# A change to a kernel

A Trainium2 kernel in Tile. Each change is traced through the code before it is run; then its result is given, and at the end why.

## The inputs

From the reference program:

~~~python
D_MODEL = 1024
BATCH = 1
SEQ = 128
DEPTH = 1
DEC_BATCH = 1
DEC_SEQ = 512
PAST_LEN = 128
GRID_W = 64
EPS = 1e-6
CONV_W = 3
N_BRANCH = 4
D_A = 256
H_B = 4
DK_B = 64
DV_B = 64
DQK_B = H_B * DK_B
D_B = H_B * DV_B
HGRN_CHUNK = 32
H_C = 4
HD_C = 64
D_C = H_C * HD_C
NA_ROWS = 8
NA_COLS = 16
NA_QCB = NA_COLS
NA_KCB = 2 * NA_COLS
G_D = 4
D_D = 256
CHUNK_D = 128
D_FF = 2816
IN_SIZES = (D_A, D_A, D_A, DQK_B, DQK_B, DQK_B, D_B, D_B, D_C, D_C, D_C, D_D, D_D)
W_IN = sum(IN_SIZES)
IN_SPLITS = tuple(int(s) for s in np.cumsum(IN_SIZES)[:-1])
kernel_name = 'hybrid_gated_mixers_diffusion_step'
_drawn_inputs = setup_inputs
def setup_inputs(seed: int = 0) -> dict:
    key = jax.random.key(seed)
    ks = jax.random.split(key, 32)
    f32 = jnp.float32
    D = D_MODEL
    def nrm(i, shape, scale):
        return jax.random.normal(ks[i], shape, f32) * scale
    return {
        'x_prompt': nrm(0, (BATCH, SEQ, D), 1.0),
        'x_sample': nrm(1, (DEC_BATCH, DEC_SEQ, D), 1.0),
        'cache_k': nrm(2, (DEC_BATCH, DEPTH, H_C, PAST_LEN, HD_C), 1.0),
        'cache_v': nrm(3, (DEC_BATCH, DEPTH, H_C, PAST_LEN, HD_C), 1.0),
        'state_hgrn': nrm(4, (DEC_BATCH, DEPTH, 2, H_B, DK_B, DV_B), 0.5),
        'c': nrm(5, (DEC_BATCH, D), 1.0),
        'c_ctx': nrm(6, (D,), 1.0),
        'norm1_g': 1.0 + nrm(7, (DEPTH, D), 0.05),
        'norm2_g': 1.0 + nrm(8, (DEPTH, D), 0.05),
        'w_ada': nrm(9, (DEPTH, D, 6 * D), 0.5 * D ** -0.5),
        'b_ada': nrm(10, (DEPTH, 6 * D), 0.01),
        'w_in': nrm(11, (DEPTH, D, W_IN), D ** -0.5),
        'conv_a_w': nrm(12, (DEPTH, CONV_W, D_A), CONV_W ** -0.5),
        'conv_a_b': nrm(13, (DEPTH, D_A), 0.01),
        'hgrn_lb': nrm(14, (DEPTH, 2, DQK_B), 0.5),
        'hgrn_norm_g': 1.0 + nrm(15, (DEPTH, D_B), 0.05),
        'na_rpb': nrm(16, (DEPTH, H_C, 2 * NA_ROWS - 1, 2 * NA_COLS - 1), 0.1),
        'gmlp_norm_g': 1.0 + nrm(17, (DEPTH, D_D), 0.05),
        'gmlp_ws': nrm(18, (DEPTH, G_D, CHUNK_D, CHUNK_D), CHUNK_D ** -0.5),
        'gmlp_b': 1.0 + nrm(19, (DEPTH, G_D, CHUNK_D), 0.05),
        'w_br_a': nrm(20, (DEPTH, D_A, D), D_A ** -0.5),
        'w_br_b': nrm(21, (DEPTH, D_B, D), D_B ** -0.5),
        'w_br_c': nrm(22, (DEPTH, D_C, D), D_C ** -0.5),
        'w_br_d': nrm(23, (DEPTH, D_D, D), D_D ** -0.5),
        'w_gate': nrm(24, (DEPTH, D, N_BRANCH * D), D ** -0.5),
        'b_gate': nrm(25, (DEPTH, N_BRANCH * D), 0.01),
        'w_o': nrm(26, (DEPTH, D, D), D ** -0.5),
        'w_up': nrm(27, (DEPTH, D, 2 * D_FF), D ** -0.5),
        'ffn_conv_w': nrm(28, (DEPTH, CONV_W, 2 * D_FF), CONV_W ** -0.5),
        'ffn_conv_b': nrm(29, (DEPTH, 2 * D_FF), 0.01),
        'w_down': nrm(30, (DEPTH, D_FF, D), D_FF ** -0.5),
        'final_norm_g': 1.0 + nrm(31, (D,), 0.05),
    }
def setup_inputs(seed=0):
    import zlib
    import numpy as np
    out = dict(_drawn_inputs(seed))
    spreads = {}
    factors = {'cache_k': 5.01,
     'cache_v': 4.28,
     'state_hgrn': 8.0,
     'norm2_g': 3.999,
     'b_ada': 3.288,
     'conv_a_b': 47.643,
     'hgrn_norm_g': 8.0,
     'na_rpb': 64.0,
     'gmlp_norm_g': 6.602,
     'gmlp_b': 6.509,
     'b_gate': 8.0,
     'ffn_conv_b': 8.0}
    for name, (base, spread) in spreads.items():
        noise = np.random.default_rng([zlib.crc32(name.encode()), seed]).standard_normal(out[name].shape)
        drawn = base * np.exp(spread * noise) if base else spread * noise
        out[name] = __import__('jax').numpy.asarray(drawn.astype(out[name].dtype))
    for name, factor in factors.items():
        out[name] = (out[name] * factor).astype(out[name].dtype)
    return out
~~~

## The kernel

This version passes the check below. Parts that the changes do not touch are left out, as marked.

~~~python
from contextlib import ExitStack
import numpy as np
import concourse.bass as bass
import concourse.tile as tile
from concourse import mybir
from concourse._compat import with_exitstack
F32 = mybir.dt.float32
F32R = mybir.dt.float32r
U8 = mybir.dt.uint8
AF = mybir.ActivationFunctionType
ALU = mybir.AluOpType
AX = mybir.AxisListType
P = 128
HD = [4, 5, 2.1, 7, 2.2, 1.4, 1.5, 5, 2.0, 2, 11]
OUTS = 1
NPAIR = 22
# ... lines 17 to 22 stand in the diff
XE = ()
T = 640
TS = 512
HC = 320
D = 1024
EPS = 1e-6
DFF = 2816
NFF = DFF // P
OFF = dict(ax=0, ab=256, ac=512, q=768, ff=1024, fb=1280, i=1536, g=1792,
           cq=2048, ck=2304, cv=2560, du=2816, dv=3072)
SECTIONS = ["ff", "fb", "q", "i", "g", "dv", "du", "ck", "cq", "cv", "ac", "ax", "ab"]
C_C, C_BADA, C_N1, C_N2 = 0, 16, 64, 72
C_CAW, C_CAB, C_LB, C_HN, C_GN, C_BG = 80, 86, 88, 92, 94, 96
PREV = [(0, 320, 1), (320, 511, 321), (512, 639, 513)]
NEXT = [(1, 320, 0), (320, 512, 319), (513, 640, 512)]
@with_exitstack
def tile_step(ctx: ExitStack, tc: tile.TileContext, a: dict, outs: list, dbg=None):
    nc = tc.nc
    y_prompt, y_sample, o_ck, o_cv, o_st = outs
    PSUM = bass.MemoryType.PSUM
    const = ctx.enter_context(tc.tile_pool(name="const", bufs=1))
    big = ctx.enter_context(tc.tile_pool(name="big", bufs=1))
    wp = ctx.enter_context(tc.tile_pool(name="wp", bufs=3))
    rp = ctx.enter_context(tc.tile_pool(name="rp", bufs=3))
    gp = ctx.enter_context(tc.tile_pool(name="gp", bufs=4))
    dram = ctx.enter_context(tc.tile_pool(name="dram", bufs=1, space=bass.MemoryType.DRAM))
    sp = ctx.enter_context(tc.tile_pool(name="sp", bufs=2))
    psg = ctx.enter_context(tc.tile_pool(name="psg", bufs=2, space=PSUM))
# ... lines 51 to 70 left out
    def start(gen, delay=0.0, slack=1.0):
        jobs.append([now[0] + delay, gen, slack])
    def drain(done):
        busy[0] = True
        while not done():
            assert jobs
            for j in list(jobs):
                step(j)
            now[0] += 1.0
        busy[0] = False
    cnt = [0]
    def nm(s):
        cnt[0] += 1
        return f"{s}_{cnt[0]}"
    def region(tag, shape, dt=F32):
        return big.tile(shape, dt, tag=tag, name=nm(tag))
    def pm():
        return psm.tile([P, 512], F32, tag="m", name=nm("m"))
    def pg():
        return psg.tile([P, 2, 512], F32, tag="g", name=nm("g"))
# ... lines 91 to 100 left out
    ten, vec, pool, act, mm = nc.tensor, nc.vector, nc.gpsimd, nc.scalar.activation, nc.tensor.matmul
    ovec, opool, oact = Ordered(nc.vector), Ordered(nc.gpsimd), Ordered(nc.scalar).activation
    def dump(name, ap):
        if dbg is not None and name in dbg:
# ... lines 105 to 129 left out
    xreg0 = region("X0", [P, 2560])
    xreg1 = region("X1", [P, 2560])
    xreg2 = region("F", [P, 2560])
# ... lines 133 to 156 left out
    def ada_job(j, raw):
        m = pm()
        for k in range(8):
            g = k % 4
            mm(m[32 * g:32 * g + 32, 0:256], scv[:, k, :], raw[:, k, :],
               start=(k < 4), stop=(k >= 4), tile_position=(0, 32 * g))
        pe(1.0)
        ad = gp.tile([P, 256], F32, tag="gt", name=nm("ad"))
# ... lines 165 to 171 left out
        red = sp.tile([P, 2, 2], F32, tag="red", name=nm("red"))
# ... lines 173 to 179 left out
    growd = dram.tile([2, 16, P], F32, name="growd")
    def ada_cols(fs, tag, homes, gap):
        cr = region(tag, [P, 2, D])
# ... lines 183 to 192 left out
        for f in fs:
            load(f + 1)
            raw = raws.pop(f)
            junk = gp.tile([P, D], mybir.dt.bfloat16, tag="gt", name=nm("junk"))
            ar = sp.tile([P, 2], F32, tag="red", name=nm("ar"))
            for v in range(2):
                tc.keep_in_program_order(
                    vec.scalar_tensor_tensor(raw if v else junk, raw, 1.0, cr[:, v], ALU.mult, ALU.mult,
# ... lines 201 to 211 left out
            while "hgrn_out" in R and "hgrn_done" not in R:
                yield 1
        R["ada%d" % fs[-1]] = True
    def col_home(f):
        if f % 2 == 0:
            return region("H", [P, D])
        if "tots" not in R:
            return need("X0", "DX0", [P, 2560])[:, 1280:1280 + D]
        return need("A", "A2", [P, 2560])[:, 0:D]
    def gain_rows(i):
# ... lines 222 to 224 left out
        g = sp.tile([16, P], F32, tag="gr", name=nm("gr"), bufs=1)
        act(g, m[0:16, 0:P], AF.Copy)
        nc.sync.dma_start(growd[i], g)
    def gain_load(i, tag):
        g = region(tag, [P, 2, D])
# ... lines 230 to 237 left out
    def x_norm(t):
        junk = wp.tile([P, 2, 512], F32, tag="w", name=nm("junk"))
# ... lines 240 to 245 left out
        rstd(st1[:, 8 + t:9 + t], st1[:, t:t + 1], 1, 1.0 / D)
# ... lines 247 to 280 left out
    def wsplit(raw, w):
        n = 1
        act(w[0], raw, AF.Copy)
        vec.tensor_tensor(w[1], raw, w[0].bitcast(F32), ALU.subtract)
    def feat(src, kt=8):
        raw = rp.tile([P, kt, P], F32, tag="raw", name=nm("raw"))
        nc.sync.dma_start(raw, src)
        def prep(parts=False, tag=None):
            if tag is None:
                w = wp.tile([P, 2, kt, P], F32R, tag="w", name=nm("w"))
            else:
                w = region(tag, [P, 2, kt, P], F32R)
            act(w[:, 0], raw, AF.Copy)
            low = lambda: vec.tensor_tensor(w[:, 1], raw, w[:, 0].bitcast(F32), ALU.subtract)
# ... lines 295 to 299 left out
    def rows(src, nk, nc_, tag=None, dma=False):
        raw = rp.tile([P, nk, nc_], F32, tag="raw", name=nm("raw"))
        nc.sync.dma_start(raw, src)
        def prep():
            if tag is None:
                w = wp.tile([P, 2, nk, nc_], F32R, tag="w", name=nm("w"))
            else:
                w = big.tile([P, 2, nk, nc_], F32R, tag=tag, name=nm("w"))
            if dma:
                act(w[:, 0], raw, AF.Copy)
                low_dma(w[:, 1].rearrange("p a b -> p (a b)"), raw.rearrange("p a b -> p (a b)"))
            else:
                wsplit(raw, (w[:, 0], w[:, 1]))
# ... lines 313 to 331 left out
    def c2(ap):
        return ap.rearrange("p (c t) -> p c t", c=2)
    R = {}
    def need(tag, key, shape, dt=F32):
        if key not in R:
            R[key] = region(tag, shape, dt)
        return R[key]
    def evac_in(sec, n, ps):
        psv = None if isinstance(ps, list) else ps[:, :, 0:HC]
        if sec in ("ff", "fb"):
            d = 0 if sec == "ff" else 1
            ff = need("A", "FF", [P, 2, 2, T])
# ... lines 344 to 349 left out
            else:
                act(c2(ff[:, d, n]), psv, AF.Sigmoid)
                act(c2(kk[:, d, n]), psv, AF.Sigmoid, scale=-1.0)
# ... lines 353 to 356 left out
        elif sec == "q":
            dd = need("D", "HD", [P, 2560])
            act(c2(dd[:, n * T:(n + 1) * T]), psv, AF.Silu)
        elif sec == "g":
            o = need("MG1", "HO", [P, 2560])
            act(c2(o[:, 1280 + n * T:1280 + (n + 1) * T]), psv, AF.Silu)
        elif sec == "du":
            x0 = need("X0", "DX0", [P, 2560])
            act(c2(x0[:, n * T:(n + 1) * T]), psv, AF.Copy)
        elif sec in ("ac", "ax", "ab"):
            if (sec, n) == ("ac", 0):
                drain(lambda: "hgrn_out" in R)
            y = need("MG0", "YA", [P, 2, 2, T])
            if sec == "ac":
                act(c2(y[:, 0, n]), psv, AF.Copy)
                return
            if sec == "ab":
                drain(lambda: "conv" in R)
            x = y[:, 0 if sec == "ax" else 1, n]
            vec.tensor_tensor(c2(x), psv, c2(x), ALU.mult)
            if (sec, n) == ("ab", 1):
                drain(lambda: "ada39" in R)
                R["ya"] = split_y("A", y[:, 1].rearrange("p n t -> p (n t)"))
        elif sec in ("ck", "cq", "cv"):
            if sec == "cv":
                dst = need("G", "CG", [P, 1280])[:, n * T:(n + 1) * T]
            else:
                f = need("F", "CF", [P, 2560])
                o = 0 if sec == "ck" else 1280
                dst = f[:, o + n * T:o + (n + 1) * T]
            sc = 0.125 if sec == "cq" else 1.0
            cg, cw = (4, 16) if sec == "cq" else (8, 8)
            dv = dst[:, 0:TS].rearrange("p (g r c) -> p r g c", g=cg, r=8)
            for (b, r0, r1) in ((0, 0, 5), (1, 5, 8)):
# ... lines 391 to 396 stand in the diff
        qq = region("C", [P, 2, 2, T])
        at = region("MG0", [P, 2, 10, P])
        sq = hd[:, 0:1280]
        ksum = hd[:, 1280:2560]
        vt = he[:, 1280:2560]
        f2 = lambda x: x.rearrange("p n t -> p (n t)")
        vec.tensor_tensor(ksum, f2(kk[:, 0]), f2(kk[:, 1]), ALU.add)
        vec.tensor_tensor(f2(qq[:, 0]), sq, f2(ff[:, 1]), ALU.mult)
        vec.tensor_tensor(f2(qq[:, 1]), sq, f2(ff[:, 0]), ALU.mult)
        yield 1
        def along(x):
            m = pm()
            mv = m[:, 0:20].rearrange("p (r i) -> p i r", r=2)
            for i in range(10):
                mm(mv[:, i, :], x[:, i * P:(i + 1) * P], heads, start=True, stop=True)
                pe(0.22)
                yield 0.5
            return m
        vec.tensor_tensor(ksum, ksum, sq, ALU.mult)
# ... lines 416 to 436 left out
        tot = sp.tile([P, 2, 2, 5], F32, tag="tot", name=nm("tot"), bufs=1)
# ... lines 438 to 496 left out
        stt = sp.tile([P, 2, 2, 64], F32, tag="stt", name=nm("stt"), bufs=1)
# ... lines 498 to 533 left out
        while "g_done" not in R:
# ... lines 535 to 537 left out
        sg = ho[:, 1280:2560]
        o2 = f2(kk[:, 0])
        ss = sp.tile([P, 20], F32, tag="hss", name=nm("hss"), bufs=1)
# ... lines 541 to 552 left out
                    mm(m[:, h * 64:(h + 1) * 64], at[:, par, pr * 5 + t, :],
                       vt[:, t * 256 + h * 64:t * 256 + (h + 1) * 64],
                       start=(t == 4), stop=(t == 4 or par == 1), skip_group_check=True)
                    pe(0.21)
            act(og[:, t * 256:(t + 1) * 256], m[:, 0:256], AF.Copy)
            act(o2[:, t * 256:(t + 1) * 256], m[:, 0:256], AF.Square)
            yield 0.5
        R["hgrn_out"] = True
        vec.tensor_reduce(ss, o2.rearrange("p (a v) -> p a v", v=64), AX.X, ALU.add)
        rstd(ss, ss, 20, 1.0 / 64)
        o3 = og.rearrange("p (a v) -> p a v", v=64)
        vec.tensor_tensor(o3, o3, ss.unsqueeze(2).to_broadcast([P, 20, 64]), ALU.mult)
        yield HD[10]
        for t in range(5):
            m = pm()
            for pr in range(2):
                ten.transpose(m[:, pr * P:(pr + 1) * P],
                                    og[:, t * 256 + pr * P:t * 256 + (pr + 1) * P], ident)
                pe(0.11)
                s = sg[:, pr * T + t * P:pr * T + (t + 1) * P]
# ... lines 573 to 581 stand in the diff
        act(wf[:, 0], y, AF.Copy)
        vec.tensor_tensor(wf[:, 1], y, wf[:, 0].bitcast(F32), ALU.subtract)
        return w
    def gmlp():
        du = R["DX0"][:, 0:1280]
        x1 = R["DX1"]
        vg, yt = x1[:, 0:1280], x1[:, 1280:2560]
        gg = region("G", [P, 1280])
        wst, brow = gg[:, 0:512], gg[:, 512:768]
        nc.sync.dma_start(wst, a["gmlp_ws"])
        for g in range(4):
            nc.sync.dma_start(brow[64 * (g % 2):64 * (g % 2) + 64, (g // 2) * P:(g // 2 + 1) * P],
                              a["gmlp_b"][0, g, :].partition_broadcast(64))
        ss = dss
        rstd(ss[:, 0:5], ss[:, 0:5], 5, 1.0 / 256)
        for t in range(5):
            v = vg[:, t * 256:(t + 1) * 256]
            vec.tensor_scalar(v, v, ss[:, t:t + 1], None, ALU.mult)
        yield 6
        for t in range(5):
# ... lines 602 to 607 left out
            for pr in range(2):
                vec.scalar_tensor_tensor(yt[:, pr * T + t * P:pr * T + (t + 1) * P],
# ... lines 610 to 613 left out
        vec.tensor_tensor(yt, yt, du, ALU.mult)
        R["yt"] = yt
# ... lines 616 to 628 left out
    def attn():
        while "yd" not in R:
            yield 1
        ck, cq = R["CF"][:, 0:1280], R["CF"][:, 1280:2560]
        cv = R["CG"]
        x0 = region("X0", [P, 2560])
        x1 = region("X1", [P, 2560])
        bm = region("B", [P, 2560])
        yc = region("C", [P, 2, 2, T], F32R)
# ... lines 638 to 655 left out
        offs = [0, 2, 4, 6, 1, 3, 5]
        for g in range(0, 7, 2):
            grp = offs[g:g + 2]
            m = pm()
            for j, o in enumerate(grp):
                for pr in range(2):
                    ten.transpose(m[:, (j * 2 + pr) * P:(j * 2 + pr + 1) * P],
                                        cv[:, pr * T + o * 64:pr * T + o * 64 + P], ident)
                pe(0.22)
            n_ = len(grp) * 256
            vec.tensor_copy(vw[:, g * 256:g * 256 + n_], m[:, 0:n_])
            yield 0.4
        m = pm()
        for pr in range(2):
            ten.transpose(m[:, pr * P:(pr + 1) * P], ck[:, pr * T + TS:(pr + 1) * T], ident)
            pe(0.11)
        vec.tensor_copy(ktk, m[:, 0:256])
        nc.sync.dma_start(o_ck[0, 0].rearrange("h s d -> s h d"), ktk.rearrange("p (h d) -> p h d", h=4))
        m = pm()
        for pr in range(2):
# ... lines 676 to 681 stand in the diff
        s4 = spt[0][:, 0:512]
        for par in range(2):
            b = slice(64 * par, 64 * par + 64)
            m = pm()
            for pr in range(2):
                c = slice(pr * T + TS, (pr + 1) * T)
                mm(m[:, pr * P:(pr + 1) * P], cq[b, c], ck[b, c], start=True, stop=True)
                pe(0.21)
            i = 2 * par
            vec.tensor_reduce(ast[:, i:i + 2], m[:, 0:256].rearrange("p (h k) -> p h k", h=2),
                              AX.X, ALU.max, negate=True)
            for pr in range(2):
                act(s4[:, (i + pr) * P:(i + pr + 1) * P], m[:, pr * P:(pr + 1) * P], AF.Exp,
                    bias=ast[:, i + pr:i + pr + 1], accum_out=ast[:, 4 + i + pr:5 + i + pr])
        vec.reciprocal(ast[:, 8:12], ast[:, 4:8])
        s43 = s4.rearrange("p (h k) -> p h k", h=4)
        vec.tensor_tensor(s43, s43, ast[:, 8:12].unsqueeze(2).to_broadcast([P, 4, P]), ALU.mult)
        yield 4
        m = pm()
        for h in range(4):
# ... lines 702 to 714 left out
        act(yc[:, 0, :, TS:T], mo, AF.Copy)
        vec.tensor_tensor(yc[:, 1, :, TS:T], mo, yc[:, 0, :, TS:T].bitcast(F32), ALU.subtract)
# ... lines 717 to 719 left out
        def s1(u):
            pr, n, _ = units_[u]
            c0 = chunk0[n]
            mg = (2, 1, 1, 0)[n]
            mv = (0, 1, 1, 2)[n]
            ms = []
            for hh_ in range(2):
                if n == 0 and pr == 1:
                    nc.sync.dma_start(eb[hh_], a["rpbe"][pr * 2 + hh_])
                pool.tensor_tensor(btt[:, hh_, 0:256], eb[hh_][:, mg * 64:mg * 64 + 256],
                                   mk[:, mv * 256:(mv + 1) * 256], ALU.add)
                ms.append(pm())
# ... lines 732 to 758 left out
        def s3(u):
# ... lines 760 to 762 left out
            for j in range(3):
                for hh_ in range(2):
                    h = pr * 2 + hh_
                    if j < 2:
                        i = offs.index(c0 + 2 * j)
                        v = vw[:, i * 256 + h * 64:i * 256 + h * 64 + 64]
                    else:
                        v = ccv[:, h * 64:(h + 1) * 64]
                    mm(mo[64 * hh_:64 * hh_ + 64, 0:P], v, ptt[(u + hh_) % 3][:, j * P:(j + 1) * P],
                       start=(j == 0), stop=(j == 2))
                    pe(0.15)
            hv = yc[:, 0, pr, 0:TS].rearrange("p (r n c) -> p n r c", r=8, n=4)[:, n]
            lv = yc[:, 1, pr, 0:TS].rearrange("p (r n c) -> p n r c", r=8, n=4)[:, n]
            mov = mo[:, 0:P].rearrange("p (r c) -> p r c", r=8)
            act(hv, mov, AF.Copy)
            vec.tensor_tensor(lv, mov, hv.bitcast(F32), ALU.subtract)
        s1(0)
        yield 2 * HD[2]
        for u in range(0, 16, 2):
# ... lines 782 to 792 stand in the diff
    def plain(ld, cp):
        units.append((ld, lambda pr: pr(), cp))
    SLACK = {"q": 1.3, "du": 1.4, "ax": 1.0, "cv": 1.1}
    starts = {"q": hgrn, "du": gmlp, "ax": conva, "cv": attn}
    def in_tile(sec, n, w):
        ps = pg()
        gemm(ps, w, 0, 8, xhk, xlk)
        evac_in(sec, n, ps)
        if n == 1:
# ... lines 802 to 807 stand in the diff
        if kh == 0:
            g0, g1 = pg(), pg()
            R[sec + "_ps"] = [g0[:, 0, :], g0[:, 1, :], g1[:, 0, :], g1[:, 1, :], pm()]
            if sec == "i":
                dst = need("E", "HE", [P, 2560])[:, 1280:2560]
            else:
                dst = region("X1", [P, 2560])
                R["DX1"] = dst
            R[sec + "_dst"] = dst
        dst = R[sec + "_dst"]
        for t in range(5):
            o = R[sec + "_ps"][t][:, 0:256]
            for k in range(4):
                ts = slice(t * P, (t + 1) * P)
                kx = kh * 4 + k
                for i, (x, h) in enumerate(((xhk, 0), (xlk, 0), (xhk, 1))):
                    mm(o, x(kx)[:, ts], w[:, h, k, :], start=(kx == 0 and i == 0), stop=(kx == 7 and i == 2))
                tick(0.33)
            if kh == 1:
                v = dst[:, t * 256:(t + 1) * 256]
                act(v, o, AF.Copy)
                if sec == "dv":
                    act(dst[:, 1280 + t * 256:1280 + (t + 1) * 256], v, AF.Square,
                        accum_out=dss[:, t:t + 1])
        if kh == 1:
            R[sec + "_done"] = True
    TOK = ["i", "dv"]
    for s in SECTIONS:
        for n in range(2):
            if s in TOK:
                plain(lambda s=s, n=n: rows(a["w_tok"][TOK.index(s), n], 4, 256),
                      lambda w, s=s, n=n: tok_tile(s, n, w))
            else:
                plain(lambda s=s, n=n: feat(a["w_in"][OFF[s] // P + n]),
                      lambda w, s=s, n=n: in_tile(s, n, w))
# ... lines 843 to 858 stand in the diff
        gc = C_BG + GI[br] * 8 + n
        act(c2(gt), ps[:, :, 0:HC], AF.Sigmoid, bias=p1[:, gc:gc + 1])
        if n == 0:
            drain(lambda: "y" + br in R and "hgrn_done" in R)
        if bi == 0 and n % 4 == 0:
            merged.append(region("MG%d" % (n // 4), [P, 4, T]))
        y = R["y" + br]
        pb = pg()
        gemm(pb, w, 8, 2, lambda k: y[:, 0, k, :], lambda k: y[:, 1, k, :])
        mg = merged[n // 4][:, n % 4, :]
        pbv = pb[:, :, 0:HC]
        if bi == 0:
            vec.tensor_tensor(c2(mg), pbv, c2(gt), ALU.mult)
        else:
            vec.tensor_tensor(c2(gt), pbv, c2(gt), ALU.mult)
            vec.tensor_tensor(mg, mg, gt, ALU.add)
        if bi == 3:
            if n % 2 == 0:
                mh.append(region(MHT[n // 2], [P, 2, 2, T], F32R))
            w_ = mh[n // 2]
            act(w_[:, 0, n % 2, :], mg, AF.Copy)
            vec.tensor_tensor(w_[:, 1, n % 2, :], mg, w_[:, 0, n % 2, :].bitcast(F32), ALU.subtract)
    for bi in range(4):
        for n in range(8):
            if (bi, n % 4) in PAIRS:
                continue
            br = BR[bi]
            def ld_(bi=bi, n=n, br=br):
                return feat(a["w_gate"][GI[br] * 8 + n], 10)
            def cp(w, bi=bi, n=n):
                gate_tile(bi, n, w)
# ... lines 890 to 921 stand in the diff
        act(h, x, AF.Copy)
        vec.tensor_tensor(l, x, h.bitcast(F32), ALU.subtract)
    def gp_id(p_):
        return PAIRS[p_]
# ... lines 926 to 939 stand in the diff
        ovec.tensor_tensor(w, x, h.bitcast(F32), ALU.subtract)
    def g_a(p_, r):
        w = gw[p_, "A"] = gunit(p_, 0)
        x = r[0][:, 0:8].rearrange("p (i k) c -> p i k c", i=2)
        oact(w[:, 0:2], x, AF.Copy)
        low(w[:, 2:4], x, w[:, 0:2])
        if "H" not in gx:
            gx["H"] = region("H", [P, 2, 4, P], F32R)
        gw[p_, "br"] = [w[:, 4], gx["H"][:, p_ % 2]]
        for b, x in zip(gw[p_, "br"], r):
            oact(b[:, 0:2], x[:, 8:10], AF.Copy)
            low(b[:, 2:4], x[:, 8:10], b[:, 0:2])
    def g_sums(p_, r):
        if "S" not in gx:
            gx["S"] = region("S0", [P, 4, 4, P])
        s = gx["S"]
        b11, b21, b22, b12 = blocks(r)
        ovec.tensor_tensor(s[:, 0], b11, b12, ALU.add)
        ovec.tensor_tensor(s[:, 1], s[:, 0], b22, ALU.add)
        ovec.tensor_tensor(s[:, 2], b12, b22, ALU.add)
        ovec.tensor_tensor(s[:, 3], s[:, 1], b21, ALU.add)
    def g_b(p_):
        s = gx["S"]
# ... lines 963 to 967 left out
    def g_c(p_, r):
        c = gw[p_, "C"]
        for i, x in enumerate((gx["S"][:, 3], r[1][:, 0:4])):
            oact(c[:, i], x, AF.Copy)
            low(c[:, 2 + i], x, c[:, i])
    PROD = {1: ("A", 0, 2), 2: ("A", 1, 3), 5: ("B", 0, 2), 6: ("B", 1, 3), 7: ("B", 4, 4),
            4: ("C", 0, 2), 3: ("C", 1, 3)}
    def gprod(o, p_, i, first):
# ... lines 976 to 978 left out
        xh_, xl_ = gx["x"][i]
        for k in range(4):
            for j, (w, x) in enumerate(((wh, xh_), (wh, xl_), (wl, xh_))):
                mm(o, w[:, k, :], x[:, k, :], start=(first and k == 0 and j == 0),
                   stop=(k == 3 and j == 2), skip_group_check=True)
            tick(0.44)
    def g_branch(p_, i):
        y = R["y" + BR[gp_id(p_)[0]]]
        w = gw[p_, "br"][i]
        pb = pg()
        for c in range(2):
            s = slice(c * HC, (c + 1) * HC)
            for k in range(2):
                for j, (h, x) in enumerate(((0, 0), (0, 1), (2, 0))):
                    mm(pb[:, c, 0:HC], w[:, h + k, :], y[:, x, k, s],
                       start=(k == 0 and j == 0), stop=(k == 1 and j == 2))
                tick(0.44)
        return pb[:, :, 0:HC]
    def g_merge(p_, i, pb):
# ... lines 998 to 1005 stand in the diff
        gc = C_BG + GI[BR[bi]] * 8 + n + 4 * i
        oact(o, x, AF.Sigmoid, bias=p1[:, gc:gc + 1])
    def g_pair(p_, r):
        n, q = p_ + 1, p_ - 1
        inner, nx = p_ < GPAIR, n < GPAIR
        if inner:
            b1, b3 = pm()[:, 0:HC], pm()[:, 0:HC]
            ga = gw[p_, "gt", 0] = gp.tile([P, T], F32, tag="gt", name=nm("ga"))
            gb = gw[p_, "gt", 1] = gp.tile([P, T], F32, tag="gt", name=nm("gb"))
            gprod(b1, p_, 1, True)
            oact(b3 if q >= 0 else ga[:, 0:HC], b1, AF.Copy)
# ... lines 1017 to 1032 stand in the diff
        oact(gb[:, 0:HC], b1, AF.Copy)
        if nx:
            g_sums(n, r[n])
        b2 = pm()[:, 0:HC]
        gprod(b2, p_, 5, True)
        if nx:
            g_b(n)
        gprod(b1, p_, 7, False)
        oact(gb[:, HC:T], b1, AF.Copy)
        pb = g_branch(p_, 0)
        ovec.tensor_tensor(gb[:, HC:T], b2, gb[:, HC:T], ALU.subtract)
        if nx:
            g_c(n, r[n])
            if n + 1 < GPAIR:
                r[n + 1] = gp_load(n + 1)
        gprod(b1, p_, 4, False)
        g_sig(p_, 0, ga[:, HC:T], b1)
        gprod(b2, p_, 3, False)
# ... lines 1051 to 1056 stand in the diff
        g_c(0, r[0])
        return r
    def g_all(r):
        drain(lambda: "gx" in R)
        r[1] = gp_load(1)
        fixed[0] = True
        for p_ in range(GPAIR + 1):
            if p_ == GPAIR:
                fixed[0] = False
                for j in range(GATES + 1, GATES + 3):
                    ld[j] = units[j][0]()
                    rd[j] = units[j][1](ld[j])
            g_pair(p_, r)
        for n in range(0, 8, 2):
            mh.append(region(MHT[n // 2], [P, 2, 2, T], F32R))
            x = merged[n // 4][:, n % 4:n % 4 + 2, :]
            act(mh[-1][:, 0], x, AF.Copy)
            vec.tensor_tensor(mh[-1][:, 1], x, mh[-1][:, 0].bitcast(F32), ALU.subtract)
    if GPAIR:
        GATES = len(units)
        units.append((lambda: {0: gp_load(0)}, g_first, g_all))
# ... lines 1078 to 1081 left out
    def wo_tile(nh, kk_, w):
        if (nh, kk_) == (0, 0):
            start(up_early(), 1)
            drain(lambda: "ada39" in R)
            grows["g1"] = gain_load(0, "F")
            xr0 = region("X0", [P, 2560])
            xr1 = region("X1", [P, 2560])
            xr2 = region("G", [P, 1280])
# ... lines 1090 to 1098 left out
        for t in range(5):
# ... lines 1100 to 1109 left out
            tmp = gp.tile([P, 512], F32, tag="gt", name=nm("wt"))
# ... lines 1111 to 1117 left out
    x2d = dram.tile([5, P, D], F32, name="x2d")
    def norm2(t):
        if not hh:
            hh.append(region("XH", [P, 4, 4, HC], F32R))
            hh.append(region("XL0", [P, 2, 4, HC], F32R))
            hh.append(region("C", [P, 2, D]))
            hh.append(region("XL1", [P, 2, 4, HC]))
# ... lines 1125 to 1127 left out
        rstd(st2[:, 8 + t:9 + t], st2[:, t:t + 1], 1, 1.0 / D)
        vec.tensor_scalar(xn, x2[t], st2[:, 8 + t:9 + t], None, ALU.mult)
        if t == 2:
            hh.append(region("X0", [P, 2, 4, HC]))
# ... lines 1132 to 1136 left out
        for q in range(2):
# ... lines 1138 to 1142 left out
            for (c, c0, c1, i0, i1) in parts:
                f = hh[3 + c][:, q]
                for k in range(4):
                    kk_ = q * 4 + k
                    sc, bi = modt[:, 32 + kk_, v:v + 1], modt[:, 24 + kk_, v:v + 1]
                    if q == 0 or t > 2:
                        act(f[:, k, c0:c1], m[:, k * P + i0:k * P + i1], AF.Identity, scale=sc, bias=bi)
                    else:
                        vec.tensor_scalar(f[:, k, c0:c1], m[:, k * P + i0:k * P + i1], sc, bi,
# ... lines 1152 to 1159 left out
                vec.tensor_tensor(w[:, 1, :, c0:c1], f[:, :, c0:c1], w[:, 0, :, c0:c1].bitcast(F32),
                                  ALU.subtract)
# ... lines 1162 to 1167 left out
    actd = dram.tile([NPAIR, P, T + 1], F32, name="actd")
    fx = {}
    up = {}
    def up_load(p_):
        r = []
        for h in range(2):
            if h == 1 and p_ % 2 == 1:
                r.append(region("G", [P, 2, 4, P]))
            else:
                r.append(rp.tile([P, 2, 4, P], F32, tag="raw", name=nm("raw")))
            nc.sync.dma_start(r[h], a["w_up"][p_, h])
        return r
    def unit(p_, i):
        tag = None if p_ % 2 else ("MG1" if p_ == 0 else "MG0", "E", "C")[i]
        if tag is None:
            return wp.tile([P, 5, 4, P], F32R, tag="w", name=nm("w"))
        return region(tag, [P, 5, 4, P], F32R)
    def up_ah(p_, raw):
        w = up[p_, "A"] = unit(p_, 0)
        oact(w[:, 0:2], raw, AF.Copy)
# ... lines 1188 to 1190 left out
    def up_al(p_, raw):
        w = up[p_, "A"]
        ovec.tensor_tensor(w[:, 2:4], raw, w[:, 0:2].bitcast(F32), ALU.subtract)
    def sums(p_):
        if "S" not in fx:
            fx["S"] = region("F", [P, 5, 4, P])
        return fx["S"]
    upd = dram.tile([4, P, 5, 4, P], F32, name="upd")
    def up_early():
# ... lines 1200 to 1203 left out
        for r, p_, h in ((r2, 2, 0), (r3, 3, 0), (ra, 0, 0), (rb, 0, 1), (r1, 1, 0)):
            nc.sync.dma_start(r, a["w_up"][p_, h].rearrange("p a b c -> p (a b) c"))
        flat = lambda v: v.rearrange("p a b c -> p (a b) c")
        def part(hi, lo, v):
            act(hi, v, AF.Copy)
            vec.tensor_tensor(lo, v, hi.bitcast(F32), ALU.subtract)
        yield UE[0]
        for r, tag, i in ((r2, "XL0", 0), (r3, "C", 1)):
            w = region(tag, [P, 4, 4, P], F32R)
            part(flat(w[:, 0:2]), flat(w[:, 2:4]), r)
            nc.sync.dma_start(upd[i][:, 0:4], w.bitcast(F32))
            yield UE[1]
        for p_, r, tag in ((0, ra, "MG1"), (1, r1, "S0")):
            w = up[p_, "A"] = region(tag, [P, 4, 4, P], F32R)
            part(flat(w[:, 0:2]), flat(w[:, 2:4]), r)
# ... lines 1219 to 1228 left out
        part(flat(b[:, 0:2]), flat(b[:, 2:4]), s[:, 0:8])
        part(b[:, 4], c[:, 4], q[2])
        nc.sync.dma_start(upd[2], b.bitcast(F32))
        yield UE[1]
        for i, v in enumerate((q[3], b22)):
            part(c[:, i], c[:, 2 + i], v)
# ... lines 1235 to 1239 left out
    def up_sums(p_, r, part):
        s = sums(p_)
        (b11, b21), (b22, b12) = [[x[:, i] for i in range(2)] for x in r]
        if part == 0:
            ovec.tensor_tensor(s[:, 0], b11, b12, ALU.add)
            ovec.tensor_tensor(s[:, 1], s[:, 0], b22, ALU.add)
            ovec.tensor_tensor(s[:, 2], b12, b22, ALU.add)
        else:
            ovec.tensor_tensor(s[:, 3 + p_ % 2], s[:, 1], b21, ALU.add)
# ... lines 1249 to 1255 left out
    def up_bl(p_):
        s, b, c = sums(p_), up[p_, "B"], up[p_, "C"]
        ovec.tensor_tensor(b[:, 2:4], s[:, 0:2], b[:, 0:2].bitcast(F32), ALU.subtract)
        ovec.tensor_tensor(c[:, 4], s[:, 2], b[:, 4].bitcast(F32), ALU.subtract)
# ... lines 1260 to 1264 left out
    def prod(o, p_, i, first, part=None):
# ... lines 1266 to 1269 left out
        for k in range(4) if part is not None else ():
            for j, (w, x) in enumerate(((wl, xh_),) if part else ((wh, xh_), (wh, xl_))):
                mm(o, w[:, k, :], x[:, k, :], start=(first and not part and k == 0 and j == 0),
                   stop=(part == 1 and k == 3), skip_group_check=True)
                tick(0.147)
        for k in range(4) if part is None else ():
# ... lines 1276 to 1279 left out
    def up_start(p_):
# ... lines 1281 to 1291 left out
        else:
            for part in range(2):
                prod(up[p_, "b"][0], p_, 1, True, part)
                prod(b3, p_, 2, True, part)
# ... lines 1296 to 1298 left out
    def first_copy(p_):
        s1 = up[p_, "s1"] = gp.tile([P, HC], F32, tag="gt", name=nm("s1"))
        oact(s1, up[p_, "b"][0], AF.Copy)
    def first_sum(p_):
        ovec.tensor_tensor(ubuf(p_, 0)[:, 1:1 + HC], up[p_, "b3"], up[p_, "s1"], ALU.add)
    UW = 642
    def ubuf(p_, i):
        key = ("MG1", "X0")[i] + "u"
        if key not in fx:
            fx[key] = region(key[:-1], [P, 2560])
            for j in range(4):
                z = fx[key][:, UW * j:UW * j + 1]
                opool.memset(z, 0.0)
                if j < 3:
                    opool.memset(fx[key][:, UW * j + TS + 1:UW * j + TS + 2], 0.0)
        o = UW * (p_ % 3)
        return fx[key][:, o:o + UW + 1]
# ... lines 1316 to 1320 left out
    def xz():
        if "z" not in fx:
            fx["z"] = region("X1", [P, 2560])
# ... lines 1324 to 1330 left out
    def taps(p_, i):
        n = p_ + 22 * i
        u, z = ubuf(p_, i), up[p_, "z", i]
        ovec.scalar_tensor_tensor(z, u[:, 0:641], p2[:, n:n + 1], z, ALU.mult, ALU.add)
        ovec.scalar_tensor_tensor(z, u[:, 2:643], p2[:, 88 + n:89 + n], z, ALU.mult, ALU.add)
    def gate(p_):
        oact(up[p_, "z", 1], up[p_, "z", 1], AF.Silu)
    def gated(p_):
        za, zg = up[p_, "z", 0], up[p_, "z", 1]
        ovec.tensor_tensor(zg, zg, za, ALU.mult)
# ... lines 1341 to 1349 left out
    def up_pair(p_, r):
# ... lines 1351 to 1359 left out
        if q >= 0:
            oact(tmp(2), up[q, "b"][0], AF.Copy)
            for (i0, i1, c) in S2:
                ovec.tensor_tensor(ubuf(q, 1)[:, c:c + i1 - i0], up[q, "b"][1][:, i0:i1], tmp(2)[:, i0:i1],
                                  ALU.subtract)
# ... lines 1365 to 1382 left out
        if inner:
            if p_ + 2 < NPAIR:
                r[p_ + 2] = up_load(p_ + 2)
            elif p_ + 2 == NPAIR:
                fx["a01"] = rp.tile([P, 2, T], F32, tag="raw", name=nm("raw"))
# ... lines 1388 to 1401 left out
        if q >= 0:
            prod(up[q, "b"][1], q, 3, False)
            ovec.tensor_tensor(ubuf(q, 1)[:, 1:1 + HC], up[q, "b"][1], tmp(q % 2), ALU.subtract)
# ... lines 1405 to 1414 left out
    def operands(c0, c1):
        if "t" not in fx:
            fx["t"] = region("X1", [P, 2, 4, HC])
            x6, x5, x7 = fx["xx"] = [region(t, [P, 2, 4, HC], F32R) for t in "ABD"]
            fx["x"].update({i: (x[:, 0], x[:, 1]) for i, x in ((6, x6), (5, x5), (7, x7), (4, hh[1]))})
        x6, x5, x7 = fx["xx"]
        t5, t6 = [fx["t"][:, i, :, c0:c1] for i in range(2)]
        a11, a12, a21, a22 = [hh[3 + i][:, j, :, c0:c1] for i in range(2) for j in range(2)]
        def split(w, x, dma=False):
# ... lines 1424 to 1427 left out
            else:
                ovec.tensor_tensor(w[:, 1], x, w[:, 0].bitcast(F32), ALU.subtract)
        ovec.tensor_tensor(t5, a21, a22, ALU.subtract)
        ovec.tensor_tensor(t6, t5, a11, ALU.subtract)
        split(x6, t6)
        split(x5, t5, c0 == 0)
        ovec.tensor_tensor(a21, a11, a21, ALU.subtract)
        split(x7, a21)
        ovec.tensor_tensor(t6, a12, t6, ALU.add)
    def operand3():
        x3 = region("XL1", [P, 2, 4, HC], F32R)
        oact(x3[:, 0], fx["t"][:, 1], AF.Copy)
        ovec.tensor_tensor(x3[:, 1], fx["t"][:, 1], x3[:, 0].bitcast(F32), ALU.subtract)
        fx["x"][3] = x3[:, 0], x3[:, 1]
    def up_all(_):
        fx["x"] = {1: (hh[0][:, 0], hh[0][:, 1]), 2: (hh[0][:, 2], hh[0][:, 3])}
        up_back(2, "A", unit(2, 0), 0, 4)
        up_back(3, "A", unit(3, 0), 1, 4)
        up_back(0, "B", unit(0, 1), 2, 5)
        drain(lambda: "n2_2" in R)
        for p_ in range(BRIDGE):
            up_start(p_)
            if p_ == 1:
                drain(lambda: "n2_3" in R)
                operands(0, 192)
        drain(lambda: "n2_4" in R)
# ... lines 1454 to 1457 left out
        for p_ in range(NPAIR + 1):
# ... lines 1459 to 1464 left out
        def down_home():
            if "col" not in fx:
                fx["col"] = region("X1", [P, 2560])
            return fx["col"][:, 0:D]
        start(ada_cols(range(40, 48), "MG1", lambda f: region("H", [P, D]) if f % 2 else down_home(), 5))
    units.append((lambda: None, lambda pr: None, up_all))
    ag = {}
    AGT = ["E", "C", "A", "B", "D"]
    def actk(nh, k):
        if k < 2:
            if nh == 0:
                return fx["a01"][:, k]
            if "fn" not in fx:
                fx["fn"] = region("F", [P, 2560])
# ... lines 1479 to 1492 left out
    def x2r(tag):
        if tag not in x2v:
            r = x2v[tag] = region(tag, [P, 1280 if tag == "G" else 2560])
            for i in range(1 if tag == "G" else 2):
                nc.sync.dma_start(r[:, i * D:(i + 1) * D], x2d[i + dict(X0=0, X1=2, G=4)[tag]])
        return x2v[tag]
    st3 = const.tile([P, 24], F32, name="st3")
    def down_prep(nh, kk_, pr):
# ... lines 1501 to 1508 left out
        for k in (2 * kk_, 2 * kk_ + 1):
# ... lines 1510 to 1513 left out
            vec.tensor_tensor(hl[1], actk(nh, k), hl[0].bitcast(F32), ALU.subtract)
            sl.append(hl)
        return w, sl
    def down_tile(nh, kk_, ws):
        if (nh, kk_) == (0, 3):
            x2[0:2] = [x2r("X0")[:, 0:1024], x2r("X0")[:, 1024:2048]]
            x2[4] = x2r("G")[:, 0:1024]
        if (nh, kk_) == (0, 10):
            drain(lambda: "ada47" in R)
            grows["g2"] = gain_load(1, "S0")
            x2[2:4] = [x2r("X1")[:, 0:1024], x2r("X1")[:, 1024:2048]]
# ... lines 1525 to 1533 left out
        if nh == 1 and kk_ >= 8:
            acc.setdefault("hold", []).append(ws)
# ... lines 1536 to 1539 left out
        for t in range(5):
            halves = ((0, 256), (256, 512)) if nh == 1 and t == 4 else ((0, 512),)
            for c0, c1 in halves:
                for bi, (w, sl) in enumerate(batch):
                    for k in range(2):
                        for i, (hx, hw) in enumerate(((0, 0), (0, 1), (1, 0))):
                            mm(acc[nh][t + c0 // 256][:, 0:c1 - c0], sl[k][hx][:, t * P:(t + 1) * P], w[:, hw, k, c0:c1],
                               start=(kk_ == 0 and k == 0 and i == 0),
                               stop=(last and bi == len(batch) - 1 and k == 1 and i == 2))
# ... lines 1549 to 1551 left out
    def down_out(nh, t, c0, c1):
        v = 0 if t < 4 else 1
        cs = slice(nh * 512 + c0, nh * 512 + c1)
        tmp = gp.tile([P, 512], F32, tag="gt", name=nm("dt"))[:, 0:c1 - c0]
# ... lines 1556 to 1560 left out
        if nh == 0:
            act(tmp, xs, AF.Square, accum_out=q)
            pool.tensor_tensor(xs, xs, fg[:, cs], ALU.mult)
            vec.tensor_scalar(q, q, 1.0 / D, EPS, ALU.mult, ALU.add)
# ... lines 1565 to 1567 left out
        vec.scalar_tensor_tensor(q, q1, 1.0 / D, q, ALU.mult, ALU.add)
# ... lines 1569 to 1580 left out
    for nh in range(2):
        for kk_ in range(11):
            units.append((lambda nh=nh, kk_=kk_: rows(a["w_down"][nh, kk_], 2, 512, None, False),
# ... lines 1584 to 1597 left out
    def hpair(p_, lows=()):
# ... lines 1599 to 1604 left out
        for k in ks:
# ... lines 1606 to 1609 left out
            vec.tensor_tensor(xlk(k), hx, xh[:, k, :].bitcast(F32), ALU.subtract)
# ... lines 1611 to 1620 left out
    lmr = region("G", [P, 5, 32])
# ... lines 1622 to 1680 left out
    vec.tensor_tensor(lbx, p1[:, C_LB:C_LB + 4], p1[:, C_LB:C_LB + 4], ALU.subtract)
# ... lines 1682 to 1684 left out
    vec.tensor_tensor(lb, lbe, lbe, ALU.subtract)
# ... lines 1686 to 1689 left out
    for p_ in (2, 3):
# ... lines 1691 to 1697 left out
    for h in range(2):
        nc.sync.dma_start(hdr[h], xT[h])
    rd[3] = ld[3](tag="E")
    nc.gpsimd.tensor_copy(lmask, lmr)
    for i in range(3):
        sgemm(3, (i,))
        sec, n = SECTIONS[i // 2], i % 2
        evac_in(sec, n, sps[i])
# ... lines 1706 to 1713 left out
def host_arrays(inputs):
# ... lines 1715 to 1732 left out
    arr["w_ada"] = tiles(w[:, :2 * D], 8, 256)
    arr["w_adt"] = np.ascontiguousarray(w[:, 2 * D:].T.reshape(32, P, D))
# ... lines 1735 to 1772 left out
def build(arrays, dbg_shapes=None):
    import concourse.bacc as _bacc
    nc = _bacc.Bacc("TRN2", target_bir_lowering=False, num_devices=1, dynamic_dma_scratch_size=4096)
    args = {k: nc.dram_tensor(f"in_{k}_dram", v.shape, mybir.dt.from_np(v.dtype), kind="ExternalInput").ap()
            for k, v in arrays.items()}
# ... lines 1778 to 1780 left out
    if dbg_shapes:
        dbg = {k: nc.dram_tensor(f"dbg_{k}", s, F32, kind="ExternalOutput").ap() for k, s in dbg_shapes.items()}
# ... lines 1783 to 1785 left out
def kernel(**inputs):
# ... lines 1787 to 1789 left out
    r = _run(nc, [{f"in_{k}_dram": v for k, v in arrays.items()}], core_ids=[0])
    return tuple(r.results[0][f"out_{i}_dram"] for i in range(len(_OUTS)))
~~~

## The check

Each version is built for the chip and then run in the instruction-level simulator with its race detector on. The run must end, and the outputs must be finite and agree with the reference within bounds. A version can fail by a data race, a semaphore race, a deadlock, NaN or inf, wrong values, a read of memory that it has not written, or a refusal by the build. The simulator fills memory that was never written with NaN and refuses most reads of bytes that still belong to an earlier tile. Tile gives a tile its slot at its first write; tiles of one tag take their slots in the order in which the code first writes them, while other ready work may be reordered; a deadlock over slots is found when the kernel is built. The race detector takes semaphore waits and drains, with what follows from them, as order. Queue order serves between TensorE's matmuls and transposes, except in the row-tile case below; on another engine it does not order a compute instruction's write after an earlier compute instruction's read, whatever the distance. It also counts as data races, when nothing orders them, two engines on one PSUM bank and 32-partition quadrant, reads included; two matmuls from different row tiles of one tiling mode into one bank and quadrant; and two Pool instructions in which different Q7 cores both read or both write the same 16 partitions, the cores being counted from each operand's start partition. A wait on an engine's compute instruction covers its earlier compute instructions. Most reads of SBUF or PSUM bytes last written under another tensor's name are refused, padding included.

## Change 1, to the kernel above

~~~diff
--- before.py
+++ after.py
@@ -17,6 +17,7 @@
 BRIDGE = 4
 LORD = "w0 1 5 w1 w2 2 6 3 7"
 SPL = 0
+NPL = 2
 WARM = [80, 120]
 UE = [5, 3]
 XP = ()
@@ -391,6 +392,7 @@
                 src = ps[:, b, 0:(r1 - r0) * 64].rearrange("p (r g c) -> p r g c", g=cg, c=cw)
                 act(dv[:, r0:r1], src, AF.Copy, scale=sc)
             act(dst[:, TS:T], ps[:, 1, 192:320], AF.Copy, scale=sc)
+    ybd, ycd = [dram.tile([P, 2, 2, T], F32, name=n) for n in ("ybd", "ycd")]
     def hgrn():
         ff, kk, hd = R["FF"], R["KK"], R["HD"]
         he = need("E", "HE", [P, 2560])
@@ -573,9 +575,9 @@
                 vec.scalar_tensor_tensor(s, m[:, pr * P:(pr + 1) * P],
                                          p1[:, C_HN + pr:C_HN + pr + 1], s, ALU.mult, ALU.mult)
             yield 0.4
-        R["yb"] = split_y("E", sg)
+        nc.sync.dma_start(ybd, split_y("D", sg).bitcast(F32))
         R["hgrn_done"] = True
-        R["yd"] = split_y("D", R["yt"])
+        R["yd"] = split_y("E", R["yt"])
     def split_y(tag, y):
         w = region(tag, [P, 2, 2, T], F32R)
         wf = w.rearrange("p h k t -> p h (k t)")
@@ -676,6 +678,7 @@
             ten.transpose(m[:, pr * P:(pr + 1) * P], cv[:, pr * T + TS:(pr + 1) * T], ident)
             pe(0.11)
         vec.tensor_copy(vpt, m[:, 0:256])
+        R["cg"] = True
         nc.sync.dma_start(o_cv[0, 0].rearrange("h s d -> s h d"), vpt.rearrange("p (h d) -> p h d", h=4))
         yield 0.4
         ast = sp.tile([P, 48], F32, tag="ast", name=nm("ast"), bufs=1)
@@ -782,11 +785,14 @@
             if u < 14:
                 s1(u + 2)
                 yield HD[6]
+            if u == 14:
+                R["scores"] = True
             for i in range(2):
                 s2(u + i)
                 yield 1.2
             s3(u)
             yield HD[8]
+        nc.sync.dma_start(ycd, yc.bitcast(F32))
         R["yc"] = yc
     ld, rd = {}, {}
     units = []
@@ -802,6 +808,8 @@
             R[sec + "_done"] = True
         if n == 1 and sec in starts:
             start(starts[sec](), 1.5, SLACK[sec])
+            if sec == "cv":
+                start(g_operands())
             if sec == "q":
                 start(ada_cols(range(16, 40), "S0", col_home, HD[4]), HD[7])
     def tok_tile(sec, kh, w):
@@ -843,16 +851,13 @@
     hdr = dram.tile([2, P, 4, T], F32, name="hdr")
     BR = ["d", "a", "b", "c"]
     GI = dict(a=0, b=1, c=2, d=3)
-    PAIRS = [(bi, n) for bi in range(1, 4) for n in range(4)]
+    PAIRS = [(0, n) for n in range(NPL, 4)] + [(bi, n) for bi in range(1, 4) for n in range(4)]
     GPAIR = len(PAIRS)
-    ycd = dram.tile([P, 2, 2, T], F32, name="ycd")
     merged = []
     MHT = ["E", "A", "B", "D"]
     mh = []
     def gate_tile(bi, n, w):
         br = BR[bi]
-        if (bi, n) == (0, 0):
-            start(g_operands())
         ps = pg()
         gemm(ps, w, 0, 8, xhk, xlk)
         gt = gp.tile([P, T], F32, tag="gt", name=nm("gt"))
@@ -890,32 +895,32 @@
             plain(ld_, cp)
     gx, gw = {}, {}
     def g_operands():
-        while "yc" not in R:
+        while "cg" not in R:
             yield 1
-        nc.sync.dma_start(ycd, R["yc"].bitcast(F32))
-        f = [region(t, [P, 2, 4, HC]) for t in "CB"]
-        for c in range(2):
-            for h in range(2):
-                nc.sync.dma_start(f[c][:, h], hdr[h][:, :, c * HC:(c + 1) * HC])
-        yield 8
-        (a11, a12), (a21, a22) = [[x[:, h] for h in range(2)] for x in f]
-        ops = {i: region(t, [P, 2, 4, HC], F32R) for i, t in ((6, "X0"), (5, "X1"), (7, "F"))}
-        gx["x"] = {i: (x[:, 0], x[:, 1]) for i, x in ops.items()}
+        d, g = region("D", [P, 2, 4, HC]), region("G", [P, 4, HC])
+        part = lambda h, c: hdr[h][:, :, c * HC:(c + 1) * HC]
+        for x, h, c in ((d[:, 0], 0, 1), (d[:, 1], 1, 1), (g, 0, 0)):
+            nc.sync.dma_start(x, part(h, c))
+        yield 12
+        a21, a22, a11 = d[:, 0], d[:, 1], g
+        vec.tensor_tensor(a22, a21, a22, ALU.subtract)
+        yield 2
+        vec.tensor_tensor(a21, a11, a21, ALU.subtract)
+        yield 2
+        vec.tensor_tensor(a11, a22, a11, ALU.subtract)
+        gx["x"] = {}
         for i, h, c in ((1, 0, 0), (2, 1, 0), (4, 1, 1), (3, 0, 1)):
             cs = slice(c * HC, (c + 1) * HC)
             gx["x"][i] = xh[:, 4 * h:4 * h + 4, cs], xl[h][:, :, cs]
-        gx["t3"] = a12
-        vec.tensor_tensor(a22, a21, a22, ALU.subtract)
-        yield 1.5
-        vec.tensor_tensor(a21, a11, a21, ALU.subtract)
-        yield 1.5
-        vec.tensor_tensor(a11, a22, a11, ALU.subtract)
-        yield 1.5
-        vec.tensor_tensor(a12, a12, a11, ALU.add)
-        yield 1.5
-        for i, x in ((6, a11), (5, a22), (7, a21)):
+        for i, x, t, key in ((7, a21, "F", "scores"), (5, a22, "X1", "yc"), (6, a11, "X0", "yc")):
+            while key not in R:
+                yield 1
+            y = region(t, [P, 2, 4, HC], F32R)
+            gx["x"][i] = y[:, 0], y[:, 1]
             g_split(i, x)
             yield 1.5
+        nc.sync.dma_start(a22, part(1, 0))
+        gx["t3"] = a22, a11
         R["gx"] = True
     def g_split(i, x):
         h, l = gx["x"][i]
@@ -926,14 +931,14 @@
     def gp_load(p_):
         bi, n = gp_id(p_)
         r = [rp.tile([P, 10, P], F32, tag="raw", name=nm("raw"))]
-        r.append(region("G", [P, 10, P]) if p_ % 2 == 0 else rp.tile([P, 10, P], F32, tag="raw", name=nm("raw")))
+        r.append(region("G", [P, 10, P]) if p_ % 2 else rp.tile([P, 10, P], F32, tag="raw", name=nm("raw")))
         for h in range(2):
             nc.sync.dma_start(r[h], a["w_gp"][GI[BR[bi]] * 4 + n, h])
         return r
     def gunit(p_, i):
         if p_ % 2 == 0:
             return wp.tile([P, 5, 4, P], F32R, tag="w", name=nm("w"))
-        return region("CBD"[i], [P, 5, 4, P], F32R)
+        return region("BCD"[i], [P, 5, 4, P], F32R)
     def blocks(r):
         return [x[:, 4 * i:4 * i + 4] for x in r for i in range(2)]
     def low(w, x, h):
@@ -998,8 +1003,10 @@
         bi, n = gp_id(p_)
         n += 4 * i
         gt = gw[p_, "gt", i]
-        ovec.tensor_tensor(c2(gt), pb, c2(gt), ALU.mult)
         mg = merged[n // 4][:, n % 4, :]
+        ovec.tensor_tensor(c2(gt if bi else mg), pb, c2(gt), ALU.mult)
+        if not bi:
+            return
         ovec.tensor_tensor(mg, mg, gt, ALU.add)
     def g_sig(p_, i, o, x):
         bi, n = gp_id(p_)
@@ -1017,16 +1024,19 @@
         if q >= 0:
             g_sig(q, 1, gw[q, "gt", 1], gw[q, "gt", 1])
             g_merge(q, 1, g_branch(q, 1))
-            if PAIRS[q] == (1, 3):
-                R["yc"] = region("A", [P, 2, 2, T], F32R)
-                pool.dma_start(R["yc"], ycd)
+            if PAIRS[q] in ((0, 3), (1, 3)):
+                n_, t, y = ("yb", "E", ybd) if PAIRS[q][0] == 0 else ("yc", "A", ycd)
+                R[n_] = region(t, [P, 2, 2, T], F32R)
+                pool.dma_start(R[n_], y)
         if not inner:
             return
         if nx:
             g_a(n, r[n])
         gprod(b3, p_, 2, q < 0)
         if q < 0:
-            g_split(3, gx["t3"])
+            t3, x6 = gx["t3"]
+            ovec.tensor_tensor(t3, t3, x6, ALU.add)
+            g_split(3, t3)
             ovec.tensor_tensor(ga[:, 0:HC], b3, ga[:, 0:HC], ALU.add)
         g_sig(p_, 0, ga[:, 0:HC], b3 if q >= 0 else ga[:, 0:HC])
         gprod(b1, p_, 6, False)
@@ -1051,6 +1061,7 @@
         g_merge(p_, 0, pb)
         ovec.tensor_tensor(gb[:, 0:HC], b2, gb[:, 0:HC], ALU.subtract)
     def g_first(r):
+        drain(lambda: "ada39" in R)
         g_a(0, r[0])
         g_sums(0, r[0])
         g_b(0)
~~~

### Trace

1. The hunks in order.
 - `NPL = 2`: a new constant.
 - `ybd, ycd`: DRAM tiles of [P, 2, 2, T], made before `hgrn`.
 - End of `hgrn`: yb is split into tag D and stored to `ybd`; yd goes to tag E.
 - `attn`: sets `R["cg"]` after the last transpose of cv, sets `R["scores"]` at u == 14, and stores yc to `ycd`.
 - `in_tile`: starts `g_operands` after cv.
 - `PAIRS`: gains (0, 2) and (0, 3).
 - `g_operands`: takes its inputs in D and G instead of C and B, and leaves `gx["t3"] = a22, a11`.
 - `gp_load`: uses tag G for odd pairs. `gunit`: "BCD" instead of "CBD".
 - `g_merge`: writes mg directly for bi == 0.
 - `g_pair`: reloads yb or yc, and adds `t3 + x6` before the split.
 - `g_first`: drains on ada39.

2. PAIRS has 2 + 12 = 14 entries. For bi = 0 the loop skips n % 4 in {2, 3}, which leaves plain units at n = 0, 1, 4, 5. Does each merged half exist before a pair writes it? `n % 4 == 0` still occurs at n = 0 (MG0) and n = 4 (MG1). Pair 0 then writes columns 2 and 6, and pair 1 writes 3 and 7. In `g_merge` with bi = 0, `ovec.tensor_tensor(c2(gt if bi else mg), pb, c2(gt), ALU.mult)` is the first write of that column and returns before the add. No column is read unwritten.

3. Who writes yb before it is read? Pair 1 is (0, 3). At p_ = 2, after `g_merge(q, 1, g_branch(q, 1))`, the code makes `region("E", ...)` and loads `ybd`. The last branch reading yd in E is that same `g_branch(1, 1)`, so E's old tile has no later reader. The "b" pairs are PAIRS 6 to 9, long after p_ = 2. yc is reloaded at p_ = 6 into A, after the last "a" branch (pair 5). The reload casts F32 to F32R, which the Trainium skill's DMA page allows only on the GpSimd path; `pool.dma_start` is that path. The stores go F32 to F32 through `.bitcast(F32)`, on sync, and are legal.

4. Tag D: is it handed over in code order? `hd` is finished when `split_y("D", sg)` writes. That tile is read by the store to `ybd`. `g_operands` waits for `cg`, set in `attn`, which waits for `yd`, set after the D split. So the order is HD, yb, operands. For E, `he`'s values are last read in the output matmuls before `split_y("E", R["yt"])`. Both close.

5. F, X0 and X1 in `g_operands`. F holds CF, which `s1` reads as ck and cq. `scores` is set at u == 14, when `s1(u + 2)` for u = 12 has already been traced; the body of `s2` is left out, so whether s2 reads CF cannot be read off. X0 and X1 wait for `yc`, set after the loop of `attn`. These are consistent as far as printed.

6. The tiles of `g_operands` that outlive it. `d` is tag D, `g` is tag G. After the three subtractions, a22 holds a21 − a22 (operand 5), a21 holds operand 7, and `a11`, which is the tile `g` in G, holds operand 6. After splitting, a22 is reloaded: `nc.sync.dma_start(a22, part(1, 0))`, which is a12. Then `gx["t3"] = a22, a11`. The old code computed `a12 + a11` inside `g_operands`; now that add sits in `g_pair` at q < 0. So D and G both keep a reader there.

7. Is D reused before that reader? `gunit(1, 2)` takes D and is first written in `g_c(1, ...)`, late in `g_pair(0)`, after `ovec.tensor_tensor(t3, t3, x6, ALU.add)` and `g_split(3, t3)`. The code order is read first, write after. D closes. `gunit(1, 0)` takes B, whose bm belongs to `attn`, finished. `gunit(1, 1)` takes C, whose yc was stored to `ycd`. Both close.

8. Is G reused before that reader? `gp_load` now takes G when `p_ % 2`. `gp_load(0)` therefore uses two "raw" tiles. In `g_all`, after `drain(lambda: "gx" in R)`, the next line is `r[1] = gp_load(1)`, whose second tile is `region("G", [P, 10, P])`, written at once by `nc.sync.dma_start(r[h], ...)`. Tag G has one slot (`big` has bufs=1). The tile `g` still has its reader ahead, in `g_pair(0)`. So the DMA into G must wait for the release of `g`, and that release waits for the add `t3 + x6`.

9. That alone only delays a DMA. Does the add wait on the DMA? Trip p_ = 0 of `g_pair`: q = -1, n = 1, inner and nx true. The order traced is `gprod(b1, 0, 1, True)`, the copy of b1 to ga, then `if nx: g_a(n, r[n])`, then `gprod(b3, ...)`, then under `q < 0` the add. `g_a(1, r[1])` ends with
`for b, x in zip(gw[p_, "br"], r):` / `oact(b[:, 0:2], x[:, 8:10], AF.Copy)` / `low(b[:, 2:4], x[:, 8:10], b[:, 0:2])`.
The second x is `r[1][1]`, the G tile. `low` is `ovec.tensor_tensor(w, x, h.bitcast(F32), ALU.subtract)`.

10. Can the add pass ahead of that subtraction? Both go through `ovec = Ordered(nc.vector)`, and `fixed[0] = True` is set before the p_ loop. The body of `Ordered` is left out; its name and the flag say that vector instructions issued through it keep their code order. On the Vector engine, whose queue the Trainium skill calls strict FIFO, the subtraction then stands in front of the add. The chain closes: the add waits for the subtraction of `r[1][1]`, that waits for the DMA into G, that waits for the release of `g`, and that waits for the add. It needs no timing and has no other exit: G has one slot.

11. Would the former layout have formed it? There, G went to even pairs, `a12 + a11` was done inside `g_operands` in C and B, and `t3` needed only a12. The cycle is new, made by moving a11 to G and delaying its last use.

12. The remaining places. `g_first` drains on ada39 before `g_a(0)` takes H, which ada_cols may use; this only adds order. In `g_split(3, t3)`, the operand comes from `x[3]`, whose xh and xl slices were set in `g_operands`; its writes follow the plain gate tiles in trace order. No race appears in the added stores: reads and writes of `ybd` and `ycd` are dependencies that Tile tracks.

13. The weighing: the G cycle is met when slots are assigned at build and holds on every schedule that keeps `Ordered` in order. No printed line shows an earlier fault. The remaining doubt is the unseen body of `Ordered`: without order there, the add could be taken first and G would be freed. The forecast is a deadlock over the G slot.

Verdict before the run: it deadlocks (chance of passing: 10 in 100).

### Result

The version deadlocked.

~~~text
DeadlockException: Deadlock detected!
Tile XH_550_5988 (needed by I-5991, InstDMACopy from kernel.py::1216) is waiting for a slot of tag 'XH' of pool 'big' (bufs=1); all of that tag's slots are held by XH_32_451.
Tile XL1_551_5989 (needed by I-5992, InstDMACopy from kernel.py::1216) is waiting for a slot of tag 'XL1' of pool 'big' (bufs=1); all of that tag's slots are held by XL1_34_453.
Tile E_396_4156 (needed by I-4157, InstDMACopy from kernel.py::1030) is waiting for a slot of tag 'E' of pool 'big' (bufs=1); all of that tag's slots are held by E_243_2740.
Tile G_367_3832 (needed by I-3834, InstDMACopy from kernel.py::936) is waiting for a slot of tag 'G' of pool 'big' (bufs=1); all of that tag's slots are held by G_263_2839.
Tile H_552_5990 (needed by I-5994, InstDMACopy from kernel.py::1216) is waiting for a slot of tag 'H' of pool 'big' (bufs=1); all of that tag's slots are held by H_354_3676.
Tile F_543_5969 (needed by I-5970, InstDMACopy from kernel.py::231) is waiting for a slot of tag 'F' of pool 'big' (bufs=1); all of that tag's slots are held by F_347_3607.
Tile X1_545_5972 (needed by I-5976, InstDMACopy from kernel.py::1104) is waiting for a slot of tag 'X1' of pool 'big' (bufs=1); all of that tag's slots are held by X1_352_3663.
Tile X0_544_5971 (needed by I-5974, InstDMACopy from kernel.py::1104) is waiting for a slot of tag 'X0' of pool 'big' (bufs=1); all of that tag's slots are held by X0_359_3703.
Tile A_445_4766 (needed by I-4767, InstDMACopy from kernel.py::1030) is waiting for a slot of tag 'A' of pool 'big' (bufs=1); all of that tag's slots are held by A_328_3439.
Tile raw_389_4093 (needed by I-4095, InstDMACopy from kernel.py::936) is waiting for a slot of tag 'raw' of pool 'rp' (bufs=3); all of that tag's slots are held by raw_366_3831, raw_377_3943, raw_378_3944.
[cut]
~~~

## Trying a fix

Steps 8 to 10 found it: G_367_3832, wanted by I-3834 in `gp_load` (kernel.py::936), waits for G_263_2839, the tile `g`. The repair must end `g`'s use before `r[1] = gp_load(1)`; doing the add in `g_operands` before `R["gx"]` does. Other waits are likely downstream; the message is cut.

~~~diff
--- before.py
+++ after.py
@@ -921,5 +921,7 @@
             yield 1.5
         nc.sync.dma_start(a22, part(1, 0))
-        gx["t3"] = a22, a11
+        yield 4
+        vec.tensor_tensor(a22, a22, a11, ALU.add)
+        gx["t3"] = a22
         R["gx"] = True
     def g_split(i, x):
@@ -1035,7 +1037,5 @@
         gprod(b3, p_, 2, q < 0)
         if q < 0:
-            t3, x6 = gx["t3"]
-            ovec.tensor_tensor(t3, t3, x6, ALU.add)
-            g_split(3, t3)
+            g_split(3, gx["t3"])
             ovec.tensor_tensor(ga[:, 0:HC], b3, ga[:, 0:HC], ALU.add)
         g_sig(p_, 0, ga[:, 0:HC], b3 if q >= 0 else ga[:, 0:HC])
~~~

The last reader of `g` is now traced before `drain(lambda: "gx" in R)` returns, so the load into G waits only for work that needs none of pair 1. The sum stays in D, and `g_split(3, gx["t3"])` reads it before `g_c(1, r[1])` takes D. No tile is added; raw needs one slot for pair 1 and two for pair 2, which makes three. The doubt is a second fault behind this one, in left-out lines or the reloads of yb and yc. Chance of passing: 82 in 100.

The patched version passed the check.

The run confirms the forecast: the check passed, though the patched version was not run on a chip. The patch cures the cycle. It gives up the change's late add in `g_pair(0)`. Right after the drain on "gx" in `g_all` is an untried place for it. One detail of the forecast is false, "before `g_c(1, r[1])` takes D": `g_c` only fetches `gw[p_, "C"]`, so its tile is made earlier. The forecast's "must end `g`'s use before `r[1] = gp_load(1)`" is too strict. By the chain of steps 8 to 10, the add need only stand before `g_a(1, r[1])` in the vector order, since the load into G would then merely wait for it.

## Why change 1 failed

The deciding rule joins two facts: a tag with one slot gives it up only after its tile's last access, read or write, and `ovec` instructions keep their code order while `fixed[0]` is set. The one slot comes from the message (`bufs=1`), the kept order from the name `Ordered`, whose body is left out. Before the change, `a12 + a11` was done inside `g_operands`, with both operands in the tile of tag C, so that add was not an ordered one and did not read tag G.

On a chip. The build stops while the instructions are being ordered, so no program exists and nothing reaches a chip.

The trace in hindsight. Steps 8 to 10 decided it. Step 7 is not borne out in "is first written in `g_c(1, ...)`": `g_c` writes only the first four blocks of a tile made earlier, likely in the left-out lines of `g_b`. `g_b(1)` also comes after the add, so D still closes. Step 11 is false in "in C and B": `a11` and `a12` were both halves of `f[0]`, the tile of tag C. Its conclusion stands, since neither was in G.

Step 10 rested on the left-out body of `Ordered`; the deadlock, and its cure by moving the add out of the ordered stream to a place before the load into G, agree with that reading. Step 5 left open whether `s2` reads CF. The patched version keeps that code and passed, so no fault of the check arises there. Step 9 followed only the `low` of `g_a`; the `oact` copy that it quotes waits for the same DMA when `x` is `r[1][1]`.

To carry over. When a change moves a tile's last use later, list what must run before that use, through its operands and through any kept order on its engine. Check that none of it waits, directly or through other instructions, for a new tile that can only get the slot which the old tile still holds.
